# A change to a kernel

A Trainium2 kernel in raw Bass for eight cores. Each change is traced through the code before it is run; then its result is given, and at the end why.

## The reference

~~~python
import math
import jax, jax.numpy as jnp
from jax import lax
import numpy as np
D_MODEL = 2048
BATCH = 4
SEQ = 4096
DEPTH = 1
CHUNK = 64
Q_BLOCK = 128
EPS = 1e-6
NEG_INF = -1e30
ROPE_THETA = 10000.0
MLA_HEADS = 8
Q_LORA = 512
KV_LORA = 256
QK_NOPE = 128
QK_ROPE = 64
V_HEAD = 128
MLA_WIDTH = MLA_HEADS * V_HEAD
FOX_HEADS = 8
FOX_HEAD_DIM = 128
FOX_WIDTH = FOX_HEADS * FOX_HEAD_DIM
MIX_WIDTH = MLA_WIDTH + FOX_WIDTH
IN_SPLITS = (Q_LORA, KV_LORA, QK_ROPE, FOX_WIDTH, FOX_WIDTH, FOX_WIDTH, FOX_HEADS)
IN_DIM = sum(IN_SPLITS)
FFN_HIDDEN = ((8 * D_MODEL // 3 + 255) // 256) * 256
kernel_name = "hybrid_mla_fox_parallel_heads"
def rms_norm(x, g):
    xf = x.astype(jnp.float32)
    y = xf * lax.rsqrt(jnp.mean(xf * xf, axis=-1, keepdims=True) + EPS)
    return y.astype(x.dtype) * g
def apply_rope(x, cos, sin):
    half = x.shape[-1] // 2
    x1, x2 = x[..., :half], x[..., half:]
    return jnp.concatenate([x1 * cos - x2 * sin, x2 * cos + x1 * sin], axis=-1)
def block_attention(q, k, v, scale, causal_unit, log_decay=None):
    B, H, S, _ = q.shape
    dv = v.shape[-1]
    n_blocks = S // Q_BLOCK
    key_unit = jnp.arange(S) // causal_unit
    def one_block(i):
        start = i * Q_BLOCK
        q_i = lax.dynamic_slice_in_dim(q, start, Q_BLOCK, axis=2)
        t = start + jnp.arange(Q_BLOCK)
        s = jnp.einsum('bhqd,bhkd->bhqk', q_i, k).astype(jnp.float32) * scale
        if log_decay is not None:
            c_i = lax.dynamic_slice_in_dim(log_decay, start, Q_BLOCK, axis=2)
            s = s + c_i[..., :, None] - log_decay[..., None, :]
        allowed = key_unit[None, :] <= (t // causal_unit)[:, None]
        s = jnp.where(allowed, s, NEG_INF)
        p = jax.nn.softmax(s, axis=-1).astype(v.dtype)
        return jnp.einsum('bhqk,bhkd->bhqd', p, v)
    out = lax.map(one_block, jnp.arange(n_blocks))
    return out.transpose(1, 2, 0, 3, 4).reshape(B, H, S, dv)
def setup_inputs(seed: int = 0) -> dict:
    key = jax.random.key(seed)
    ks = jax.random.split(key, 20)
    def nrm(k, shape, fan_in):
        return jax.random.normal(k, shape, jnp.float32) * fan_in ** -0.5
    def gain(k, shape):
        return 1.0 + 0.02 * jax.random.normal(k, shape, jnp.float32)
    x = jax.random.normal(ks[0], (BATCH, SEQ, D_MODEL), jnp.float32)
    offset = jax.random.randint(ks[1], (BATCH,), 0, 4096, dtype=jnp.int32)
    positions = (jnp.arange(SEQ, dtype=jnp.int32)[None, :] + offset[:, None]).astype(jnp.int32)
    return {
        "x": x,
        "positions": positions,
        "g_attn_norm": gain(ks[2], (DEPTH, D_MODEL)),
        "w_in": nrm(ks[3], (DEPTH, D_MODEL, IN_DIM), D_MODEL),
        "b_forget": jax.random.uniform(ks[4], (DEPTH, FOX_HEADS), jnp.float32, 1.0, 4.0),
        "g_q_lat": gain(ks[5], (DEPTH, Q_LORA)),
        "w_uq": nrm(ks[6], (DEPTH, Q_LORA, MLA_HEADS * (QK_NOPE + QK_ROPE)), Q_LORA),
        "g_kv_lat": gain(ks[7], (DEPTH, KV_LORA)),
        "w_ukv": nrm(ks[8], (DEPTH, KV_LORA, MLA_HEADS * (QK_NOPE + V_HEAD)), KV_LORA),
        "g_out_mla": gain(ks[9], (DEPTH, MLA_WIDTH)),
        "g_out_fox": gain(ks[10], (DEPTH, FOX_WIDTH)),
        "w_out": nrm(ks[11], (DEPTH, MIX_WIDTH, D_MODEL), MIX_WIDTH),
        "g_ffn_norm": gain(ks[12], (DEPTH, D_MODEL)),
        "w_gate": nrm(ks[13], (DEPTH, D_MODEL, FFN_HIDDEN), D_MODEL),
        "w_up": nrm(ks[14], (DEPTH, D_MODEL, FFN_HIDDEN), D_MODEL),
        "w_down": nrm(ks[15], (DEPTH, FFN_HIDDEN, D_MODEL), FFN_HIDDEN),
        "g_final_norm": gain(ks[16], (D_MODEL,)),
    }
def reference(x, positions, g_attn_norm, w_in, b_forget, g_q_lat, w_uq, g_kv_lat,
              w_ukv, g_out_mla, g_out_fox, w_out, g_ffn_norm, w_gate, w_up, w_down,
              g_final_norm):
    B, S, _ = x.shape
    inv_freq = ROPE_THETA ** (-jnp.arange(0, QK_ROPE, 2, dtype=jnp.float32) / QK_ROPE)
    ang = positions.astype(jnp.float32)[..., None] * inv_freq
    cos = jnp.cos(ang)[:, :, None, :].astype(x.dtype)
    sin = jnp.sin(ang)[:, :, None, :].astype(x.dtype)
    split_idx = list(np.cumsum(IN_SPLITS)[:-1])
    for l in range(DEPTH):
        h = rms_norm(x, g_attn_norm[l])
        proj = h @ w_in[l]
        q_lat, kv_lat, k_rope, fq, fk, fv, f_logit = jnp.split(proj, split_idx, axis=-1)
        q = (rms_norm(q_lat, g_q_lat[l]) @ w_uq[l]).reshape(B, S, MLA_HEADS, QK_NOPE + QK_ROPE)
        q_nope, q_pe = q[..., :QK_NOPE], q[..., QK_NOPE:]
        q_pe = apply_rope(q_pe, cos, sin)
        kv = (rms_norm(kv_lat, g_kv_lat[l]) @ w_ukv[l]).reshape(B, S, MLA_HEADS, QK_NOPE + V_HEAD)
        k_nope, v_mla = kv[..., :QK_NOPE], kv[..., QK_NOPE:]
        k_pe = apply_rope(k_rope[:, :, None, :], cos, sin)
        k_pe = jnp.broadcast_to(k_pe, (B, S, MLA_HEADS, QK_ROPE))
        q_mla = jnp.concatenate([q_nope, q_pe], axis=-1).transpose(0, 2, 1, 3)
        k_mla = jnp.concatenate([k_nope, k_pe], axis=-1).transpose(0, 2, 1, 3)
        v_mla = v_mla.transpose(0, 2, 1, 3)
        o_mla = block_attention(q_mla, k_mla, v_mla, 1.0 / math.sqrt(QK_NOPE + QK_ROPE), CHUNK)
        o_mla = o_mla.transpose(0, 2, 1, 3).reshape(B, S, MLA_WIDTH)
        q_fox = fq.reshape(B, S, FOX_HEADS, FOX_HEAD_DIM).transpose(0, 2, 1, 3)
        k_fox = fk.reshape(B, S, FOX_HEADS, FOX_HEAD_DIM).transpose(0, 2, 1, 3)
        v_fox = fv.reshape(B, S, FOX_HEADS, FOX_HEAD_DIM).transpose(0, 2, 1, 3)
        log_f = jax.nn.log_sigmoid(f_logit.astype(jnp.float32) + b_forget[l].astype(jnp.float32))
        c = jnp.cumsum(log_f.transpose(0, 2, 1), axis=-1)
        o_fox = block_attention(q_fox, k_fox, v_fox, 1.0 / math.sqrt(FOX_HEAD_DIM), 1, c)
        o_fox = o_fox.transpose(0, 2, 1, 3).reshape(B, S, FOX_WIDTH)
        mixed = jnp.concatenate([rms_norm(o_mla, g_out_mla[l]), rms_norm(o_fox, g_out_fox[l])], axis=-1)
        x = x + mixed @ w_out[l]
        h2 = rms_norm(x, g_ffn_norm[l])
        x = x + (jax.nn.silu(h2 @ w_gate[l]) * (h2 @ w_up[l])) @ w_down[l]
    return rms_norm(x, g_final_norm)
~~~

## The kernel

This version passes the check below. Parts that the changes do not touch are left out, as marked.

~~~python
import contextlib
import math
import numpy as np
import concourse.bass as bass
import concourse.mybir as mybir
from concourse.bass_utils import run_bass_kernel_spmd
F32 = mybir.dt.float32
BF16 = mybir.dt.bfloat16
I32 = mybir.dt.int32
U8 = mybir.dt.uint8
AF = mybir.ActivationFunctionType
ALU = mybir.AluOpType
AX = mybir.AxisListType
D = 2048
S = 4096
NB = 32
NO = 16
FF = 5632
NCH = FF // 128
# ... lines 20 to 24 left out
ARENA_BYTES = 211968
# ... lines 26 to 37 left out
class Prog:
# ... lines 39 to 45 left out
    def op(self, eng, fn, reads=(), writes=(), dma_sem=None):
# ... lines 47 to 70 left out
        for b in reads:
            rl = self.state[b][1]
            if dma_sem is None:
                for i_ in range(len(rl)):
                    if rl[i_].eng == eng and rl[i_].dma_sem is None:
# ... lines 76 to 87 left out
    def emit(self):
        nc = self.nc
        sem_names = set()
        for e in ENGS:
            for o in self.ops[e]:
                if o.dma_sem is not None:
                    sem_names.add("d_" + o.dma_sem)
        sem_names = sorted(sem_names)
        all_names = ["e_" + e for e in ENGS] + sem_names
        with contextlib.ExitStack() as st:
            sems = {n: st.enter_context(nc.semaphore(n)) for n in all_names}
            cnt = {n: 0 for n in all_names}
            for e in ENGS:
                for o in self.ops[e]:
                    if o.dma_sem is not None:
                        n = "d_" + o.dma_sem
# ... lines 104 to 138 left out
class Arena:
    def __init__(self, P, arena_ap):
        self.P = P
# ... lines 142 to 147 left out
        self.cap = ARENA_BYTES
    def alloc(self, name, shape, dt, parts=128):
        self.uid += 1
        name = "%s#%d" % (name, self.uid)
        n = 1
        for s in shape:
            n *= s
        size = (n * _DTSZ[dt] + 63) // 64 * 64
        off = self.top
        self.top += size
        self.peak = max(self.peak, self.top)
        assert self.top <= self.cap, ("SBUF arena overflow", name, self.top)
        inh = []
        for (nm, o, s) in self.dead:
            if o < off + size and off < o + s:
                inh.extend(self.P.touch.get(nm, {}).values())
        self.P.inherit[name] = inh
        self.live.append((name, off, size))
        v = self.a[0:parts, off:off + n * _DTSZ[dt]].bitcast(dt)
        if len(shape) == 2:
            v = v.rearrange("p (a b) -> p a b", a=shape[0])
        elif len(shape) == 3:
            v = v.rearrange("p (a b c) -> p a b c", a=shape[0], b=shape[1])
        return name, v
    def at(self, name, shape, dt, off):
        self.uid += 1
        name = "%s#%d" % (name, self.uid)
        n = 1
        for s in shape:
            n *= s
        size = n * _DTSZ[dt]
        assert off % 64 == 0 and off + size <= ARENA_BYTES, (name, off, size)
        inh = []
        for (nm, o, s) in self.dead + self.live:
            if o < off + size and off < o + s:
                inh.extend(self.P.touch.get(nm, {}).values())
        self.P.inherit[name] = inh
        self.dead.append((name, off, size))
        v = self.a[:, off:off + size].bitcast(dt)
        if len(shape) == 2:
            v = v.rearrange("p (a b) -> p a b", a=shape[0])
        elif len(shape) == 3:
            v = v.rearrange("p (a b c) -> p a b c", a=shape[0], b=shape[1])
        return name, v
    def mark(self):
        return (self.top, len(self.live))
    def release(self, mark):
        top, nl = mark
        self.dead.extend(self.live[nl:])
        del self.live[nl:]
        self.top = top
def build_program():
    nc = bass.Bass("TRN2", target_bir_lowering=False)
    def din(name, shape, dt=F32):
        return nc.dram_tensor(name, list(shape), dt, kind="ExternalInput").ap()
    xT = din("xT", [8, 128, 16, 512])
    x_own = din("x_own", [S // 2, D])
# ... lines 205 to 214 left out
    w_out = din("w_out", [D, D])
    w_gate = din("w_gate", [D, FF])
    w_up = din("w_up", [D, FF])
    w_down = din("w_down", [FF, D])
# ... lines 219 to 223 left out
    g_fin = din("g_fin", [D])
# ... lines 225 to 229 left out
    dlt_d = din("c_dlt", [128, 2 * NO])
    maskM_d = din("c_maskM", [128, 512])
    maskF_d = din("c_maskF", [128, 512])
    out_d = nc.dram_tensor("out", [S // 2, D], F32, kind="ExternalOutput").ap()
    def scratch(name, shape, dt=BF16):
        return nc.dram_tensor(name, list(shape), dt, kind="Internal").ap()
    KTM = scratch("s_ktm", [8, 128, S])
    KTF = scratch("s_ktf", [8, 128, S])
    VM = scratch("s_vm", [S, 1024])
    VF = scratch("s_vf", [S, 1024])
    QTN = scratch("s_qtn", [8, 128, S // 2])
    QTP = scratch("s_qtp", [8, 64, S // 2])
    QTF = scratch("s_qtf", [8, 128, S // 2])
    OTS = scratch("s_ots", [16, 128, S // 2])
    KPE = scratch("s_kpe", [64, S])
    ROPE = scratch("s_rope", [3, 32, S], F32)
# ... lines 246 to 251 stand in the diff
        banks = [ps_all[:, i * 512:(i + 1) * 512] for i in range(8)]
        P = Prog(nc)
        A = Arena(P, arena_t[:])
        BK = [("ps", i) for i in range(8)]
        def bf_bank(i):
            return banks[i][:].bitcast(BF16).rearrange("p (a b) -> p a b", a=8)
        def dma(q, out, in_, reads, writes, sem):
            return P.op(q, lambda e: e.dma_start(out=out, in_=in_), reads=reads, writes=writes, dma_sem=sem)
        def mm(out, lhsT, rhs, start, stop, reads, writes):
            return P.op("pe", lambda e: e.matmul(out, lhsT=lhsT, rhs=rhs, start=start, stop=stop), reads=reads, writes=writes)
        def tr(out, in_, reads, writes):
            return P.op("pe", lambda e: e.transpose(out=out, in_=in_, identity=identb), reads=list(reads) + [k_identb], writes=writes)
        def act(out, in_, func, reads, writes, bias=None, scale=None, accum=None):
            kw = {}
            if bias is not None:
                kw["bias"] = bias
            if scale is not None:
                kw["scale"] = scale
            if accum is not None:
                kw["accum_out"] = accum
            return P.op("act", lambda e: e.activation(out=out, in_=in_, func=func, **kw), reads=reads, writes=writes)
        def amul(out, in_, c, reads, writes):
            return P.op("act", lambda e: e.mul(out=out, in_=in_, mul=c), reads=reads, writes=writes)
        def tcopy(eng, out, in_, reads, writes):
            if eng == "act":
                return P.op("act", lambda e: e.copy(out=out, in_=in_), reads=reads, writes=writes)
            return P.op(eng, lambda e: e.tensor_copy(out=out, in_=in_), reads=reads, writes=writes)
        def tt(eng, out, in0, in1, op, reads, writes):
            return P.op(eng, lambda e: e.tensor_tensor(out=out, in0=in0, in1=in1, op=op), reads=reads, writes=writes)
# ... lines 281 to 284 left out
        def stt(eng, out, in0, scalar, in1, op0, op1, reads, writes):
            return P.op(eng, lambda e: e.scalar_tensor_tensor(out=out, in0=in0, scalar=scalar, in1=in1, op0=op0, op1=op1), reads=reads, writes=writes)
        def memset(eng, ap, val, writes):
            return P.op(eng, lambda e: e.memset(ap, val), writes=writes)
# ... lines 289 to 294 left out
        k_epsb, epsb = A.alloc("epsb", [1], F32)
        k_oneb, oneb = A.alloc("oneb", [1], F32)
        k_hpib, hpib = A.alloc("hpib", [1], F32)
        k_rsa, rstd_att = A.alloc("rstd_att", [NO * 2], F32)
# ... lines 299 to 305 left out
        def rsqrt_mean(ssq_ap, k_ssq, n_feat, out_ap, k_out, width):
            o = cnt_sm[0] % 2
            cnt_sm[0] += 1
            lnv = lnv_all[:, o * 32:o * 32 + width]
            act(lnv, ssq_ap, AF.Ln, [k_ssq, k_epsb], [(k_lnv, o)], bias=epsb, scale=1.0 / n_feat)
            act(out_ap, lnv, AF.Exp, [(k_lnv, o)], [k_out], scale=-0.5)
# ... lines 312 to 360 left out
        k_wkl, wkl = A.alloc("wkl", [16, 384], BF16)
        off_kl = A.live[-1][1]
        k_wvf, wvf = A.alloc("wvf", [16, 1032], BF16)
        k_wql, wql = A.alloc("wql", [16, 512], BF16)
        off_ql = A.live[-1][1]
        k_wfq, wfq = A.alloc("wfq", [8, 16, 128], BF16)
        off_fq = A.live[-1][1]
        k_wfk, wfk = A.alloc("wfk", [8, 16, 128], BF16)
        off_fk = A.live[-1][1]
        k_hT, hT = A.alloc("hT", [2, 16, 512], BF16)
        off_h1 = A.live[-1][1] + 16384
        k_xs, xs = A.alloc("xs", [2, 4, 512], F32)
        off_xs = A.live[-1][1]
        k_sq, sq = A.alloc("sq", [2, 4, 512], BF16)
        off_sq = A.live[-1][1]
# ... lines 376 to 559 left out
        q0 = [lambda: st0.__setitem__("ql", u_ql(0)), lambda: u_Q(0, 0), lambda: u_qln(0, st0["ql"])]
        q0 += [lambda h=h: u_Q(0, h) for h in range(1, 8)]
        weave(q0, prep_units(2))
# ... lines 563 to 565 left out
        for f in lu[:6]:
            f()
        o_ = off_kl
        k_wkn, wkn = A.at("wkn", [2, 1024], BF16, o_)
        k_wkv, wkv = A.at("wkv", [2, 1024], BF16, o_ + 4096)
        k_wuqn, wuqn = A.at("wuqn", [4, 1024], BF16, o_ + 8192)
# ... lines 572 to 590 stand in the diff
        k_negc, negc = A.at("negc", [NB, 8], F32, o_ + 4608)
        k_maskF, maskF = A.at("maskF", [2, 2, 128], BF16, o_ + 5632)
        k_maskM, maskM = A.at("maskM", [2, 2, 128], F32, o_ + 7680)
        k_osb, osb = A.at("osb", [2, 4, 129], F32, o_ + 9728)
        k_rcb, rcb = A.at("rcb", [2, 4], F32, o_ + 13888)
        k_of, of32 = A.at("of32", [512], F32, o_ + 14336)
        o_ = off_xs
        k_trif, trif = A.at("trif", [128], F32, o_)
        k_onesf, onesf = A.at("onesf", [128], F32, o_ + 512)
        k_z, z = A.at("z", [NB, 8], F32, o_ + 1024)
        k_l, lpos = A.at("lpos", [NB, 8], F32, o_ + 2048)
        k_tb, tbc = A.at("tbc", [NB, 8], F32, o_ + 3072)
        k_pre, pre = A.at("pre", [NB, 8], F32, o_ + 4096)
        k_ps, psum_ = A.at("pairs", [NO, 8], F32, o_ + 5120)
# ... lines 605 to 613 stand in the diff
        dma("sp", maskM, maskM_d.rearrange("p (a b c) -> p a b c", a=2, b=2), [], [k_maskM], "c3")
        flog_keys = [(k_flog, n) for n in range(NB)]
        tt("dve", z, flog, bfg.unsqueeze(1).broadcast_to([128, NB, 8]), ALU.add, flog_keys + [k_bfg], [k_z])
        ts("dve", z, z, -80.0, None, ALU.max, None, [k_z], [k_z])
        act(lpos, z, AF.Exp, [k_z], [k_l], scale=-1.0)
        act(lpos, lpos, AF.Ln, [k_l, k_oneb], [k_l], bias=oneb, scale=1.0)
# ... lines 620 to 625 left out
        def c_chain1():
            lflat = lpos.rearrange("p n h -> p (n h)")
            bt, bo = nbank(), nbank()
            mm(banks[bt][:, 0:256], trif, lflat, True, True, [k_trif, k_l], [BK[bt]])
            mm(banks[bo][:, 0:256], onesf, lflat, True, True, [k_onesf, k_l], [BK[bo]])
            tcopy("dve", tbc.rearrange("p n h -> p (n h)"), banks[bo][:, 0:256], [BK[bo]], [k_tb])
# ... lines 632 to 642 left out
            for g in range(4):
                tt("dve", biasg[:, g], negc, Sx[:, 4 * g:4 * g + 1, :].broadcast_to([128, NB, 8]), ALU.subtract, [k_negc] + sxk, [(k_bg, g)])
                tt("dve", rel[:, :, 4 * g:4 * g + 4], Sx[:, 4 * g:4 * g + 1, :].broadcast_to([128, 4, 8]).rearrange("p i h -> p h i"),
                   negc[:, 8 * g:8 * g + 4, :].rearrange("p i h -> p h i"), ALU.subtract, [k_negc] + sxk, [(k_rel, g)])
            act(wrel.rearrange("p a h -> p h a"), rel, AF.Exp, [(k_rel, g) for g in range(4)], [k_wr])
        def c_chain2():
            b = nbank()
            P.op("pe", lambda e: e.transpose(out=banks[b][:, 0:128], in_=rel.rearrange("p h a -> p (h a)"), identity=identf),
                 reads=[(k_rel, g) for g in range(4)] + [k_identf], writes=[BK[b]])
            tcopy("dve", relT, banks[b][:, 0:128], [BK[b]], [k_relT])
            dma("sp", CB, relT, [k_relT], ["CB"], "cb")
# ... lines 654 to 657 left out
            f()
        c_chain2()
        o_ = off_fk
        k_cb, cb = A.at("cb", [2, S // 2], F32, o_)
        k_Q1, QT1 = A.at("QT1", [S // 2], BF16, o_ + 16384)
# ... lines 663 to 674 stand in the diff
        dma("sp", gout, g_out.partition_broadcast(128), [], [k_gout], "c12")
        memset("dve", kpeT[64:128, :], 0.0, [(k_kpeT, "z")])
        for sl in range(2):
            memset("dve", QP[64:128, sl, :], 0.0, [(k_QP, sl, "z")])
        VM_v = VM.rearrange("(n p) c -> p n c", p=128)
        VF_v = VF.rearrange("(n p) c -> p n c", p=128)
        HORD = list(range(8, 16)) + list(range(8))
        def head_loads(q, hi):
            if hi >= 16:
                return
            hh = HORD[hi]
            fox = hh >= 8
            h = hh % 8
            sl = hi % 2
            sx = q[0]
            kq, QT = QTs[sl]
# ... lines 691 to 700 stand in the diff
            else:
                dma(q, QP[0:64, sl, :], QTP[h], [("QTP", h // 2, g) for g in range(4)], [(k_QP, sl)], "QP%d%s" % (sl, sx))
        head_loads("pool", 0)
        head_loads("pool", 1)
        dma("pool", kpeT[0:64, :], KPE, [("KPE", t) for t in range(NT)], [k_kpeT], "kpe")
# ... lines 706 to 721 left out
        def m_qp(g, c, half):
# ... lines 723 to 726 left out
            dst, kd = ((qa, k_qa), (qb, k_qb))[half]
# ... lines 728 to 771 left out
        for hi, hh in enumerate(HORD):
            for g in (3, 2, 1, 0):
                ul = [(m, 0) for m in range(4 * g)] + [(4 * g + i, i) for i in range(4)]
                lst_ = []
                for (m, i) in ul:
                    dia = m >= 4 * g
# ... lines 778 to 786 left out
        for u in units:
# ... lines 788 to 791 left out
            u["pslot"] = slot_ % 8
# ... lines 793 to 795 left out
        def pks(u):
            return [(k_PT, u["pslot"] + j) for j in range(len(u["tys"]))]
        def t_qk(u):
            sl = u["hi"] % 2
            fox = u["hh"] >= 8
            kq, QT = QTs[sl]
            W = 512 - 128 * u["i"]
            q0 = u["g"] * 512 + 128 * u["i"]
# ... lines 804 to 810 stand in the diff
                    mm(banks[b][:, 0:W], kpeT[:, n * 128:(n + 1) * 128], QP[:, sl, q0:q0 + W], False, True,
                       [k_kpeT, (k_kpeT, "z"), (k_QP, sl), (k_QP, sl, "z")], [BK[b]])
        def t_sm(u):
            fox = u["hh"] >= 8
            h = u["hh"] % 8
            sl = u["hi"] % 2
            W = 512 - 128 * u["i"]
            q0 = u["g"] * 512 + 128 * u["i"]
            nt = len(u["tys"])
            s, p = u["slot"], u["pslot"]
            par = u["i"] % 2
            if fox:
                ty = u["tys"][0]
                n = blk_n(u["m"], ty)
                if u["dia"]:
                    tt("dve", banks[s][:, 0:W], banks[s][:, 0:W], cb[:, sl, q0:q0 + W], ALU.add, [BK[s], (k_cb, sl)], [BK[s]])
                act(PT[:, p, 0:W], banks[s][:, 0:W], AF.Exp, [BK[s], (k_bg, u["g"])], [(k_PT, p)], bias=biasg[:, u["g"], n, h:h + 1], scale=1.0)
            else:
                sv = ps_all[:, s * 512:(s + 2) * 512].rearrange("p (o q) -> p o q", o=2)
                if u["dia"]:
                    tt("dve", sv[:, :, 0:128], sv[:, :, 0:128], maskM[:, par], ALU.add, bks(u) + [k_maskM], bks(u))
                act(PT[:, p:p + 2, 0:W], sv[:, :, 0:W], AF.Exp, bks(u), pks(u))
# ... lines 833 to 835 left out
        def t_pv(u, step):
            hi, hh, g, i = u["hi"], u["hh"], u["g"], u["i"]
            sl = hi % 2
            fox = hh >= 8
            gs = gcount[0] % 2
            two = fox and g > 0
            if two and u["fdia"]:
                for j in range(2):
                    a = 4 * g + 2 * j
                    tt("dve", osb[:, gs, 2 * j:2 * j + 2, :], banks[4 + j][:, 0:258].rearrange("p (q d) -> p q d", q=2),
                       wrel[:, a:a + 2, hh - 8:hh - 7].broadcast_to([128, 2, 129]), ALU.mult, [BK[4 + j], k_wr], [(k_osb, gs, j)])
            for j, ty in enumerate(u["tys"]):
# ... lines 848 to 856 stand in the diff
            for j in range(2):
                bv = banks[4 + j][:, 0:258].rearrange("p (q d) -> p q d", q=2)
                if two:
                    tt("dve", osb[:, gs, 2 * j:2 * j + 2, :], bv, osb[:, gs, 2 * j:2 * j + 2, :], ALU.add, [BK[4 + j], (k_osb, gs, j)], [(k_osb, gs, j)])
                else:
                    tcopy("dve", osb[:, gs, 2 * j:2 * j + 2, :], bv, [BK[4 + j]], [(k_osb, gs, j)])
            ok = [(k_osb, gs, 0), (k_osb, gs, 1)]
            of3 = of32.rearrange("p (q d) -> p q d", q=4)
            os3 = osq.rearrange("p (q d) -> p q d", q=4)
            P.op("dve", lambda e, o=rcb[:, gs].unsqueeze(2), i_=osb[:, gs, :, 128:129]: e.reciprocal(out=o, in_=i_), reads=ok, writes=[(k_rcb, gs)])
            tt("dve", of3, osb[:, gs, :, 0:128], rcb[:, gs].unsqueeze(2).broadcast_to([128, 4, 128]), ALU.mult, ok + [(k_rcb, gs)], [k_of])
            tt("dve", obf[:, gs], of3, gout[:, hh * 128:(hh + 1) * 128].unsqueeze(1).broadcast_to([128, 4, 128]), ALU.mult, [k_of, k_gout], [(k_obf, gs)])
            tt("dve", osq, of32, of32, ALU.mult, [k_of], [k_sq2])
            P.op("dve", lambda e, o=ssq_att[:, 4 * g:4 * g + 4, hh]: e.tensor_reduce(out=o, in_=os3, axis=AX.X, op=ALU.add),
                 reads=[k_sq2], writes=[(k_ssa, g, hh)])
            def do_tr():
                b = fbank()
                bv = bf_bank(b)
# ... lines 875 to 885 stand in the diff
            for ty in u["tys"]:
                c += (W / 2.4 + 3) * (1 if u["hh"] >= 8 else 2) + (W // 128) * 57
            return c
# ... lines 889 to 894 stand in the diff
        nfox = sum(1 for u in units if u["hh"] >= 8)
        for step in range(U + 8):
            if step < U:
                t_qk(units[step])
                t_sm(units[step])
            if step == nfox:
                todo = range(nfox - 4, nfox)
            else:
                todo = [step - (4 if step < nfox else 2)]
            for v in todo:
                if 0 <= v < U and (step <= nfox or v >= nfox):
                    t_pv(units[v], step)
            while events and events[0][0] <= step:
                events.pop(0)[1]()
            if step < nfox:
                credit += act_cost(units[step]) - pe_cost(units[step])
                while fi < len(filler) and filler[fi][0] <= credit:
                    credit -= filler[fi][0]
                    filler[fi][1]()
                    fi += 1
            if step == nfox - 9:
# ... lines 916 to 1044 stand in the diff
    for j in range(8):
        r += [4 * j, 4 * j + 3] if par == 0 else [4 * j + 1, 4 * j + 2]
    return r
def key_order(par):
    ow, ot = own_blocks(par), own_blocks(1 - par)
    r = []
    for g in range(4):
        r += ow[4 * g:4 * g + 4] + ot[4 * g:4 * g + 4]
    return r
def _consts(par):
    ob, tb = own_blocks(par), own_blocks(1 - par)
# ... lines 1056 to 1058 left out
    dlt = np.zeros((2, NO), np.float32)
    for a in range(NO):
        dlt[0, a] = float(tb[a] < ob[a])
# ... lines 1062 to 1131 left out
~~~

## The check

Each version is built for the chip and then run in the instruction-level simulator with its race detector on. The run must end, and the outputs must be finite and agree with the reference within bounds. A version can fail by a data race, a semaphore race, a deadlock, NaN or inf, wrong values, a read of memory that it has not written, or a refusal by the build. The simulator fills memory that was never written with NaN and refuses most reads of bytes that still belong to an earlier tile.

## Change 1, to the kernel above

~~~diff
--- before.py
+++ after.py
@@ -246,6 +246,8 @@
     CB = scratch("s_cb", [128, 128], F32)
     KVN = scratch("s_kvn", [8, 128, 2, 512])
     QNT = scratch("s_qnt", [4, 128, 4, 512])
+    X1S = scratch("s_x1", [NO, 128, D], F32)
+    H2S = scratch("s_h2", [8, 128, 16, 128])
     with contextlib.ExitStack() as es:
         arena_t = es.enter_context(nc.sbuf_tensor("arena", [128, ARENA_BYTES], U8))
         ps_all = es.enter_context(nc.psum_tensor("bank", [128, 4096], F32))[:]
@@ -572,19 +574,25 @@
         k_wuqp, wuqp = A.at("wuqp", [4, 1024], BF16, o_ + 16384)
         k_kvn, kvn = A.at("kvn", [8, 2, 512], BF16, o_ + 24576)
         k_qnt, qnt = A.at("qnt", [4, 4, 512], BF16, o_ + 40960)
-        k_KT, KT = A.at("KT", [2, S], BF16, o_ + 57344)
-        k_V, V = A.at("V", [2, NB, 130], BF16, o_ + 73728)
-        k_Q0, QT0 = A.at("QT0", [S // 2], BF16, o_ + 90368)
+        kKT, KTb, kV, Vb = [], [], [], []
+        for sl in range(2):
+            k_, t_ = A.at("KT%d" % sl, [S], BF16, o_ + 57344 + sl * 20608)
+            kKT.append(k_)
+            KTb.append(t_)
+            k_, t_ = A.at("V%d" % sl, [NB, 130], BF16, o_ + 65536 + sl * 20608)
+            kV.append(k_)
+            Vb.append(t_)
+        k_Q0, QT0 = A.at("QT0", [S // 2], BF16, o_ + 73856)
         dma("pool", wkn, w_kn, [], [k_wkn], "wkn")
         dma("pool", wkv, w_kv, [], [k_wkv], "wkv")
         dma("pool", wuqn, w_uqn, [], [k_wuqn], "wuqn")
         dma("pool", wuqp, w_uqp, [], [k_wuqp], "wuqp")
         for t in range(NT):
-            dma("pool", kvn[:, t], KVN[t], [("KVN", t)], [(k_kvn, t)], "kvn%d" % t)
+            dma("pool", kvn[:, t], KVN[t], [("KVN", t)], [(k_kvn, t)], "wfq%d" % t)
         for g in range(4):
             dma("pool", qnt[:, g], QNT[g], [("QNT", g)], [(k_qnt, g)], "qnt%d" % g)
         for sl in range(2):
-            memset("dve", V[:, sl, :, 128:130], 1.0, [(k_V, sl, "ones")])
+            memset("dve", Vb[sl][:, :, 128:130], 1.0, [(kV[sl], "ones")])
         o_ = off_h1
         k_bg, biasg = A.at("biasg", [4, NB, 8], F32, o_)
         k_wr, wrel = A.at("wrel", [NO, 8], F32, o_ + 4096)
@@ -605,9 +613,6 @@
         k_Sx, Sx = A.at("Sx", [NO, 8], F32, o_ + 5632)
         k_rel, rel = A.at("rel", [8, NO], F32, o_ + 6144)
         k_relT, relT = A.at("relT", [128], F32, o_ + 6656)
-        k_sq2, osq = A.at("osq", [512], F32, o_ + 7168)
-        k_cq, cq = A.at("cq", [2, 512], F32, o_ + 9216)
-        k_obf, obf = A.at("obf", [2, 4, 128], BF16, o_ + 13312)
         dma("sp", trif, tri_d, [], [k_trif], "c2")
         dma("sp", onesf, ones_d, [], [k_onesf], "c2")
         dma("pool", maskF, maskF_d.rearrange("p (a b c) -> p a b c", a=2, b=2), [], [k_maskF], "c4")
@@ -663,12 +668,15 @@
         k_QP, QP = A.at("QP", [2, S // 2], BF16, o_ + 20480)
         k_gout, gout = A.at("gout", [D], F32, o_ + 28672)
         k_PT, PT = A.at("PT", [8, 512], BF16, o_ + 36864)
-        k_stg, stg = A.at("stg", [4, 512], BF16, o_ + 45056)
+        k_sq2, osq = A.at("osq", [512], F32, o_ + 45056)
+        k_obf, obf = A.at("obf", [2, 4, 128], BF16, o_ + 47104)
         o_ = off_sq
         k_OTh, OTh = A.at("OTh", [2, S // 2], BF16, o_)
-        k_vs2, vs2 = A.at("vs2", [2, 1024], BF16, o_ + 8192)
-        k_qa, qa = A.at("qa", [512], F32, o_ + 12288)
-        k_qb, qb = A.at("qb", [512], F32, o_ + 14336)
+        k_stg, stg = A.at("stg", [4, 512], BF16, off_xs)
+        k_vs2, vs2 = A.at("vs2", [2, 1024], BF16, off_xs + 4096)
+        k_cq, cq = A.at("cq", [2, 512], F32, off_xs + 8192)
+        k_qa, qa = A.at("qa", [512], F32, off_xs + 12288)
+        k_qb, qb = A.at("qb", [512], F32, off_xs + 14336)
         k_ssa, ssq_att = A.at("ssq_att", [NO, 16], F32, o_ + 16384)
         k_kpeT, kpeT = A.at("kpeT", [S], BF16, o_ + 17408)
         QTs = ((k_Q0, QT0), (k_Q1, QT1))
@@ -691,10 +699,10 @@
             KTsrc, Vsrc, Qsrc = (KTF, VF_v, QTF) if fox else (KTM, VM_v, QTN)
             ktag, vtag, qtag = ("KTF", "VF", "QTF") if fox else ("KTM", "VM", "QTN")
             for i in range(4):
-                dma(q, KT[:, sl, i * 1024:(i + 1) * 1024], KTsrc[h][:, i * 1024:(i + 1) * 1024],
-                    [(ktag, h, 2 * i), (ktag, h, 2 * i + 1)], [(k_KT, sl, i)], "KT%d_%d%s" % (sl, i, sx))
-                dma(q, V[:, sl, i * 8:(i + 1) * 8, 0:128], Vsrc[:, i * 8:(i + 1) * 8, h * 128:(h + 1) * 128],
-                    [(vtag, n) for n in range(i * 8, (i + 1) * 8)], [(k_V, sl, i)], "V%d_%d%s" % (sl, i, sx))
+                dma(q, KTb[sl][:, i * 1024:(i + 1) * 1024], KTsrc[h][:, i * 1024:(i + 1) * 1024],
+                    [(ktag, h, 2 * i), (ktag, h, 2 * i + 1)], [(kKT[sl], i)], "KT%d_%d%s" % (sl, i, sx))
+                dma(q, Vb[sl][:, i * 8:(i + 1) * 8, 0:128], Vsrc[:, i * 8:(i + 1) * 8, h * 128:(h + 1) * 128],
+                    [(vtag, n) for n in range(i * 8, (i + 1) * 8)], [(kV[sl], i)], "V%d_%d%s" % (sl, i, sx))
             dma(q, QT, Qsrc[h], [(qtag, h, g) for g in range(4)], [kq], "QT%d%s" % (sl, sx))
             if fox:
                 dma(q, cb[:, sl], CB[h * 16:(h + 1) * 16].rearrange("a t -> (a t)").partition_broadcast(128), ["CB"], [(k_cb, sl)], "cbl%d%s" % (sl, sx))
@@ -804,7 +812,7 @@
             for j, ty in enumerate(u["tys"]):
                 n = blk_n(u["m"], ty)
                 b = u["slot"] + j
-                mm(banks[b][:, 0:W], KT[:, sl, n * 128:(n + 1) * 128], QT[:, q0:q0 + W], True, fox and not u["dia"], [(k_KT, sl, n // 8), kq], [BK[b]])
+                mm(banks[b][:, 0:W], KTb[sl][:, n * 128:(n + 1) * 128], QT[:, q0:q0 + W], True, fox and not u["dia"], [(kKT[sl], n // 8), kq], [BK[b]])
                 if fox and u["dia"]:
                     mm(banks[b][:, 0:128], identb, maskF[:, u["i"] % 2, ty], False, True, [k_identb, k_maskF], [BK[b]])
                 if not fox:
@@ -848,9 +856,9 @@
                 n = blk_n(u["m"], ty)
                 for q in range(i, 4):
                     b = obank(q)
-                    mm(banks[b][:, (q % 2) * 129:(q % 2) * 129 + 129], PT[:, u["pslot"] + j, (q - i) * 128:(q - i + 1) * 128], V[:, sl, n, 0:129],
+                    mm(banks[b][:, (q % 2) * 129:(q % 2) * 129 + 129], PT[:, u["pslot"] + j, (q - i) * 128:(q - i + 1) * 128], Vb[sl][:, n, 0:129],
                        (u["first"] or two and u["fdia"]) and j == 0 and q % 2 == 0, j == len(u["tys"]) - 1 and q in u["stops"],
-                       [(k_PT, u["pslot"] + j), (k_V, sl, n // 8), (k_V, sl, "ones")], [BK[b]])
+                       [(k_PT, u["pslot"] + j), (kV[sl], n // 8), (kV[sl], "ones")], [BK[b]])
             if not u["last"]:
                 return
             gcount[0] += 1
@@ -875,11 +883,10 @@
                 for q in range(4):
                     tr(bv[:, q, :], obf[:, gs, q], [(k_obf, gs)], [BK[b]])
                 tcopy("dve", OTh[:, sl, g * 512:(g + 1) * 512], bv[:, 0:4, :].rearrange("p a b -> p (a b)"), [BK[b]], [(k_OTh, sl, g)])
-                if g == 0:
-                    dma("sp", OTS[hh], OTh[:, sl], [(k_OTh, sl, g_) for g_ in range(4)], [("OTS", hh)], "OTh%d" % sl)
+                dma("sp", OTS[hh][:, g * 512:(g + 1) * 512], OTh[:, sl, g * 512:(g + 1) * 512], [(k_OTh, sl, g)], [("OTS", hh, g)], "OTh%d_%d" % (sl, g))
             events.append((step + (6 if fox else 4), do_tr))
             if g == 0:
-                head_loads("sp", hi + 2)
+                head_loads("pool", hi + 2)
         def pe_cost(u):
             W = 512 - 128 * u["i"]
             c = 0
@@ -889,6 +896,39 @@
         def act_cost(u):
             W = 512 - 128 * u["i"]
             return 240 + 0.833 * W * len(u["tys"])
+        w_out_v = w_out.rearrange("(c p) n -> p c n", p=128)
+        OTS_v = OTS.rearrange("c d t -> d c t")
+        k_wo, wo = [], []
+        GORD = (3, 2, 1, 0)
+        k_OTg, OTg = [], []
+        k_xr, xr = [], []
+        k_gffn, gffn = None, None
+        def pre_wo():
+            for ct in range(4):
+                k_, t_ = A.at("wo%d" % ct, [16, 512], BF16, off_kl + ct * 16384 if ct < 3 else off_fk)
+                k_wo.append(k_)
+                wo.append(t_)
+                for q in range(4):
+                    dma("pool", t_[:, q * 4:(q + 1) * 4, :], w_out_v[:, q * 4:(q + 1) * 4, ct * 512:(ct + 1) * 512], [], [(k_, q)], ("wkl%d" % q, "wvf%d" % q, "wfk%d" % q, "wfk%d" % (4 + q))[ct])
+            for r in range(3):
+                k_, t_ = A.at("xr%d" % r, [D], F32, (off_xs, off_xs + 8192, off_sq + 8192)[r])
+                k_xr.append(k_)
+                xr.append(t_)
+                x_load(r)
+        def x_load(bi):
+            a = GORD[bi // 4] * 4 + bi % 4
+            r = bi % 3
+            dma("sp", xr[r], x_own[a * 128:(a + 1) * 128, :], [], [(k_xr[r], ct) for ct in range(4)], "xr%d" % r)
+        def ot_load(gi):
+            g = GORD[gi]
+            sl = gi % 2
+            if gi < 2:
+                k_, t_ = A.at("OTg%d" % sl, [16, 512], BF16, off_kl + 57344 + sl * 20608)
+                k_OTg.append(k_)
+                OTg.append(t_)
+            for i in range(2):
+                dma("pool", OTg[sl][:, i * 8:(i + 1) * 8, :], OTS_v[:, i * 8:(i + 1) * 8, g * 512:(g + 1) * 512],
+                    [("OTS", c, g) for c in range(i * 8, (i + 1) * 8)], [(k_OTg[sl], i)], "OTg%d_%d" % (sl, i))
         gcount = [0]
         fi, credit = 0, 0.0
         U = len(units)
@@ -916,129 +956,163 @@
                 while fi < len(filler):
                     filler[fi][1]()
                     fi += 1
+            if step == nfox + 20:
+                pre_wo()
+            if step == U - 30:
+                ot_load(0)
         while events:
             events.pop(0)[1]()
+        ot_load(1)
         A.release(p1_mark)
         A.release(attn_mark)
-        A.cap = ARENA_BYTES
-        k_ssum, ssum = A.alloc("ssum", [NO * 2], F32)
-        ssa_keys = [(k_ssa, g, hh) for g in range(4) for hh in range(16)]
-        P.op("dve", lambda e: e.tensor_reduce(out=ssum, in_=ssq_att.rearrange("p a (g h) -> p (a g) h", g=2), axis=AX.X, op=ALU.add),
-             reads=ssa_keys, writes=[k_ssum])
-        rsqrt_mean(ssum, k_ssum, 1024, rstd_att, k_rsa, NO * 2)
-        k_gffn, gffn = A.alloc("gffn", [D], F32)
-        k_gfin, gfin = A.alloc("gfin", [D], F32)
+        k_ssum, ssum = A.alloc("ssum", [4, 8], F32)
+        k_ss2, ss2 = A.alloc("ss2", [NO], F32)
+        k_rs2, rs2 = A.alloc("rs2", [NO], F32)
+        k_ss3, ss3 = A.alloc("ss3", [NO], F32)
+        k_rs3, rs3 = A.alloc("rs3", [NO], F32)
+        k_gffn, gffn = A.at("gffn", [D], F32, off_kl + 49152)
         dma("sp", gffn, g_ffn.partition_broadcast(128), [], [k_gffn], "c13")
-        dma("sp", gfin, g_fin.partition_broadcast(128), [], [k_gfin], "c14")
-        k_x1, x1 = A.alloc("x1", [8, D], F32)
-        k_h2T, h2T = A.alloc("h2T", [16, 1024], BF16)
-        k_ss2, ss2 = A.alloc("ss2", [8], F32)
-        k_rs2, rs2 = A.alloc("rs2", [8], F32)
-        k_ss3, ss3 = A.alloc("ss3", [8], F32)
-        k_rs3, rs3 = A.alloc("rs3", [8], F32)
-        OTS_v = OTS.rearrange("c d t -> d c t")
-        w_out_v = w_out.rearrange("(c p) n -> p c n", p=128)
+        k_h2T, h2T = A.at("h2T", [16, 1024], BF16, off_fk + 16384)
+        k_hn2, hn2 = A.at("hn2", [2, D], BF16, off_sq + 17408)
+        k_h2s, h2s = A.at("h2s", [2, 16, 128], BF16, off_sq)
+        k_w, wgu = [], []
+        for o in (off_h1, off_h1 + 4096, off_h1 + 8192, off_h1 + 12288, off_kl + 73856, off_sq + 25600):
+            k_, t_ = A.at("wgu", [16, 128], BF16, o)
+            k_w.append(k_)
+            wgu.append(t_)
         w_gate_v = w_gate.rearrange("(k p) n -> p k n", p=128)
         w_up_v = w_up.rearrange("(k p) n -> p k n", p=128)
+        NG = NCH // 4
+        def gu_load(c):
+            for j, wv in enumerate((w_gate_v, w_up_v)):
+                sl = 2 * (c % 3) + j
+                cc = c % NCH
+                dma("pool", wgu[sl], wv[:, :, cc * 128:(cc + 1) * 128], [], [k_w[sl]], "wgu%d" % sl)
+        uc = [0]
+        def out_mm(bi):
+            gi, i = bi // 4, bi % 4
+            a = GORD[gi] * 4 + i
+            g = GORD[gi]
+            ot, kot = OTg[gi % 2], k_OTg[gi % 2]
+            r = bi % 3
+            for ct in range(4):
+                bm, bf_ = ((0, 1), (2, 3), (4, 5))[uc[0] % 3]
+                uc[0] += 1
+                for c in range(16):
+                    b = bm if c < 8 else bf_
+                    mm(banks[b], ot[:, c, i * 128:(i + 1) * 128], wo[ct][:, c, :], c % 8 == 0, c % 8 == 7, [(kot, c // 8), (k_wo[ct], c // 4)], [BK[b]])
+                xs_ = xr[r][:, ct * 512:(ct + 1) * 512]
+                stt("dve", xs_, banks[bm], rstd_att[:, 2 * a:2 * a + 1], xs_, ALU.mult, ALU.add, [BK[bm], (k_rsa, g), (k_xr[r], ct)], [(k_xr[r], ct)])
+                stt("dve", xs_, banks[bf_], rstd_att[:, 2 * a + 1:2 * a + 2], xs_, ALU.mult, ALU.add, [BK[bf_], (k_rsa, g), (k_xr[r], ct)], [(k_xr[r], ct)])
+        def norm2(bi):
+            r, s_ = bi % 3, bi % 2
+            xk = [(k_xr[r], ct) for ct in range(4)]
+            dma("sp", X1S[bi], xr[r], xk, [("X1S", bi)], "x1s%d" % r)
+            act(hn2[:, s_], xr[r], AF.Square, xk, [(k_hn2, s_), (k_ss2, bi)], accum=ss2[:, bi:bi + 1])
+            rsqrt_mean(ss2[:, bi:bi + 1], (k_ss2, bi), D, rs2[:, bi:bi + 1], (k_rs2, bi), 1)
+            stt("dve", hn2[:, s_], xr[r], rs2[:, bi:bi + 1], gffn, ALU.mult, ALU.mult, xk + [(k_rs2, bi), k_gffn, (k_hn2, s_)], [(k_hn2, s_)])
+            if bi + 3 < NO:
+                x_load(bi + 3)
+        def norm2_tr(bi):
+            s_ = bi % 2
+            for half in range(2):
+                tb = 6 + half
+                bv = bf_bank(tb)
+                for kq in range(8):
+                    k = half * 8 + kq
+                    tr(bv[:, kq, :], hn2[:, s_, k * 128:(k + 1) * 128], [(k_hn2, s_)], [BK[tb]])
+                if bi < 8:
+                    dst, kd = h2T[:, half * 8:(half + 1) * 8, bi * 128:(bi + 1) * 128], (k_h2T, bi, half)
+                else:
+                    dst, kd = h2s[:, s_, half * 8:(half + 1) * 8, :], (k_h2s, s_, half)
+                tcopy("act" if half == 0 else "dve", dst, bv, [BK[tb]], [kd])
+            if bi >= 8:
+                dma("sp", H2S[bi - 8], h2s[:, s_], [(k_h2s, s_, 0), (k_h2s, s_, 1)], [("H2S", bi - 8)], "h2s%d" % s_)
+        for bi in range(NO):
+            if bi % 4 == 0:
+                g = GORD[bi // 4]
+                P.op("dve", lambda e, o=ssum[:, g], i_=ssq_att[:, 4 * g:4 * g + 4].rearrange("p a (q h) -> p (a q) h", q=2): e.tensor_reduce(out=o, in_=i_, axis=AX.X, op=ALU.add),
+                     reads=[(k_ssa, g, hh) for hh in range(16)], writes=[(k_ssum, g)])
+                rsqrt_mean(ssum[:, g], (k_ssum, g), 1024, rstd_att[:, 8 * g:8 * g + 8], (k_rsa, g), 8)
+            out_mm(bi)
+            if bi == 3:
+                ot_load(2)
+            if bi == 7:
+                ot_load(3)
+                for c in range(3):
+                    gu_load(c)
+            if bi >= 1:
+                norm2_tr(bi - 1)
+            norm2(bi)
+        k_x1, x1 = A.at("x1", [8, D], F32, off_kl)
+        k_wd, wd = A.at("wd", [8, D], BF16, off_kl + 78080)
+        k_aT, aT = A.at("aT", [2, 4, 1024], BF16, off_xs)
+        k_sg, sgt = A.at("sgt", [2, 512], F32, off_kl + 65536)
+        k_sq5, sq5 = A.at("sq5", [D], BF16, off_kl + 69632)
+        k_gfin, gfin = A.at("gfin", [D], F32, off_sq + 17408)
+        ucnt = [0]
+        dcnt = [0]
+        def wd_load(c):
+            cc = c % NCH
+            dma("pool", wd[:, c % 8, :], w_down[cc * 128:(cc + 1) * 128, :], [], [(k_wd, c % 8)], "wd%d" % (c % 8))
+        def ffn_unit(tg, c, tt_):
+            sl = 2 * (c % 3)
+            h2keys = [(k_h2T, i, hf) for i in range(tt_ * 4, tt_ * 4 + 4) for hf in range(2)]
+            bg, bu = ((0, 1), (2, 3), (4, 5))[ucnt[0] % 3]
+            ss = ucnt[0] % 2
+            ucnt[0] += 1
+            for j, b in enumerate((bg, bu)):
+                for k in range(16):
+                    mm(banks[b], wgu[sl + j][:, k, :], h2T[:, k, tt_ * 512:(tt_ + 1) * 512], k == 0, k == 15, [k_w[sl + j]] + h2keys, [BK[b]])
+            act(sgt[:, ss], banks[bg], AF.Silu, [BK[bg]], [(k_sg, ss)])
+            ga = (c // 4) % 2
+            tt("dve", aT[:, ga, c % 4, tt_ * 512:(tt_ + 1) * 512], sgt[:, ss], banks[bu], ALU.mult, [(k_sg, ss), BK[bu]], [(k_aT, ga, c % 4, tt_)])
+        def down(cs_, i):
+            for ct in range(4):
+                bk = 6 + dcnt[0] % 2
+                dcnt[0] += 1
+                for ci, c in enumerate(cs_):
+                    ga = (c // 4) % 2
+                    mm(banks[bk], aT[:, ga, c % 4, i * 128:(i + 1) * 128], wd[:, c % 8, ct * 512:(ct + 1) * 512], ci == 0, ci == len(cs_) - 1,
+                       [(k_aT, ga, c % 4, i // 4), (k_wd, c % 8)], [BK[bk]])
+                xs_ = x1[:, i, ct * 512:(ct + 1) * 512]
+                tt("dve", xs_, banks[bk], xs_, ALU.add, [BK[bk], (k_x1, i, ct)], [(k_x1, i, ct)])
+        def final(tg, i):
+            bi = tg * 8 + i
+            a = GORD[bi // 4] * 4 + bi % 4
+            xk = [(k_x1, i, ct) for ct in range(4)]
+            act(sq5, x1[:, i, :], AF.Square, xk, [k_sq5, (k_ss3, bi)], accum=ss3[:, bi:bi + 1])
+            rsqrt_mean(ss3[:, bi:bi + 1], (k_ss3, bi), D, rs3[:, bi:bi + 1], (k_rs3, bi), 1)
+            stt("dve", x1[:, i, :], x1[:, i, :], rs3[:, bi:bi + 1], gfin, ALU.mult, ALU.mult, xk + [(k_rs3, bi), k_gfin], xk)
+            dma("sp", out_d[a * 128:(a + 1) * 128, :], x1[:, i, :], xk, [("out", a)], "xo%d" % i)
+        def x1_load(tg):
+            for i in range(8):
+                dma("sp", x1[:, i, :], X1S[tg * 8 + i], [("X1S", tg * 8 + i)], [(k_x1, i, ct) for ct in range(4)], "xo%d" % i)
+        x1_load(0)
         for tg in range(2):
-            mo = A.mark()
-            k_OTg, OTg = A.alloc("OTg", [16, 1024], BF16)
-            k_wo, wo = A.alloc("wo", [2, 16, 512], BF16)
-            k_hn2, hn2 = A.alloc("hn2", [2, D], BF16)
-            k_sq4, sq4 = A.alloc("sq4", [D], BF16)
-            for i in range(4):
-                dma("sp", OTg[:, i * 4:(i + 1) * 4, :], OTS_v[:, i * 4:(i + 1) * 4, tg * 1024:(tg + 1) * 1024],
-                    [("OTS", c) for c in range(i * 4, (i + 1) * 4)], [(k_OTg, i)], "OTg%d" % i)
+            c0 = tg * NCH
+            for g in range(NG):
+                for cg in range(4):
+                    c = c0 + 4 * g + cg
+                    wd_load(c)
+                    for tt_ in range(2):
+                        ffn_unit(tg, c, tt_)
+                    if c + 3 < 2 * NCH:
+                        gu_load(c + 3)
+                    if c == 0:
+                        norm2_tr(NO - 1)
+                        dma("sp", gfin, g_fin.partition_broadcast(128), [], [k_gfin], "c14")
+                if 1 <= g < NG - 1:
+                    for i in range(8):
+                        down(range(c0 + 4 * g - 4, c0 + 4 * g), i)
+            if tg == 0:
+                for i in range(8):
+                    dma("sp", h2T[:, :, i * 128:(i + 1) * 128], H2S[i], [("H2S", i)], [(k_h2T, i, 0), (k_h2T, i, 1)], "h2l%d" % i)
             for i in range(8):
-                a = tg * 8 + i
-                dma("sp", x1[:, i, :], x_own[a * 128:(a + 1) * 128, :], [], [(k_x1, i, ct) for ct in range(4)], "xo%d" % i)
-            uc = 0
-            for ct in range(4):
-                ws = ct % 2
-                for q in range(4):
-                    dma("pool", wo[:, ws, q * 4:(q + 1) * 4, :], w_out_v[:, q * 4:(q + 1) * 4, ct * 512:(ct + 1) * 512], [], [(k_wo, ws, q)], "wo%d_%d" % (ws, q))
-                for i in range(8):
-                    a = tg * 8 + i
-                    bm, bf_ = ((0, 1), (2, 3), (4, 5))[uc % 3]
-                    uc += 1
-                    for c in range(8):
-                        mm(banks[bm][:, 0:512], OTg[:, c, i * 128:(i + 1) * 128], wo[:, ws, c, :], c == 0, c == 7, [(k_OTg, c // 4), (k_wo, ws, c // 4)], [BK[bm]])
-                    for c in range(8, 16):
-                        mm(banks[bf_][:, 0:512], OTg[:, c, i * 128:(i + 1) * 128], wo[:, ws, c, :], c == 8, c == 15, [(k_OTg, c // 4), (k_wo, ws, c // 4)], [BK[bf_]])
-                    xs = x1[:, i, ct * 512:(ct + 1) * 512]
-                    stt("dve", xs, banks[bm][:, 0:512], rstd_att[:, 2 * a:2 * a + 1], xs, ALU.mult, ALU.add, [BK[bm], k_rsa, (k_x1, i, ct)], [(k_x1, i, ct)])
-                    stt("dve", xs, banks[bf_][:, 0:512], rstd_att[:, 2 * a + 1:2 * a + 2], xs, ALU.mult, ALU.add, [BK[bf_], k_rsa, (k_x1, i, ct)], [(k_x1, i, ct)])
-            for i in range(8):
-                act(sq4, x1[:, i, :], AF.Square, [(k_x1, i, ct) for ct in range(4)], [k_sq4, (k_ss2, i)], accum=ss2[:, i:i + 1])
-            k_l2, lnv2 = A.alloc("lnv2", [8], F32)
-            act(lnv2, ss2, AF.Ln, [(k_ss2, i) for i in range(8)] + [k_epsb], [k_l2], bias=epsb, scale=1.0 / D)
-            act(rs2, lnv2, AF.Exp, [k_l2], [k_rs2], scale=-0.5)
-            for i in range(8):
-                s = i % 2
-                stt("dve", hn2[:, s], x1[:, i, :], rs2[:, i:i + 1], gffn, ALU.mult, ALU.mult, [(k_x1, i, ct) for ct in range(4)] + [k_rs2, k_gffn], [(k_hn2, s)])
-                for half in range(2):
-                    tb = 6 + half
-                    bv = bf_bank(tb)
-                    for kq in range(8):
-                        k = half * 8 + kq
-                        tr(bv[:, kq, :], hn2[:, s, k * 128:(k + 1) * 128], [(k_hn2, s)], [BK[tb]])
-                    tcopy("act" if half == 0 else "dve", h2T[:, half * 8:(half + 1) * 8, i * 128:(i + 1) * 128], bv, [BK[tb]], [(k_h2T, i, half)])
-            A.release(mo)
-            mf = A.mark()
-            k_wg, wg = A.alloc("wg", [3, 16, 128], BF16)
-            k_wu, wu = A.alloc("wu", [3, 16, 128], BF16)
-            k_wd, wd = A.alloc("wd", [8, D], BF16)
-            k_aT, aT = A.alloc("aT", [2, 4, 1024], BF16)
-            k_sg, sgt = A.alloc("sgt", [2, 512], F32)
-            h2keys = [[(k_h2T, i, hf) for i in range(tt_ * 4, tt_ * 4 + 4) for hf in range(2)] for tt_ in range(2)]
-            ucnt = [0]
-            dcnt = [0]
-            def ffn_units(g):
-                for cg in range(4):
-                    c = g * 4 + cg
-                    w3 = c % 3
-                    dma("pool", wg[:, w3], w_gate_v[:, :, c * 128:(c + 1) * 128], [], [(k_wg, w3)], "wg%d" % w3)
-                    dma("pool", wu[:, w3], w_up_v[:, :, c * 128:(c + 1) * 128], [], [(k_wu, w3)], "wu%d" % w3)
-                    dma("pool", wd[:, c % 8, :], w_down[c * 128:(c + 1) * 128, :], [], [(k_wd, c % 8)], "wd%d" % (c % 8))
-                    for tt_ in range(2):
-                        bg, bu = ((0, 1), (2, 3), (4, 5))[ucnt[0] % 3]
-                        ss = ucnt[0] % 2
-                        ucnt[0] += 1
-                        for k in range(16):
-                            mm(banks[bg][:, 0:512], wg[:, w3, k, :], h2T[:, k, tt_ * 512:(tt_ + 1) * 512], k == 0, k == 15, [(k_wg, w3)] + h2keys[tt_], [BK[bg]])
-                        for k in range(16):
-                            mm(banks[bu][:, 0:512], wu[:, w3, k, :], h2T[:, k, tt_ * 512:(tt_ + 1) * 512], k == 0, k == 15, [(k_wu, w3)] + h2keys[tt_], [BK[bu]])
-                        act(sgt[:, ss], banks[bg][:, 0:512], AF.Silu, [BK[bg]], [(k_sg, ss)])
-                        tt("dve", aT[:, g % 2, cg, tt_ * 512:(tt_ + 1) * 512], sgt[:, ss], banks[bu][:, 0:512], ALU.mult, [(k_sg, ss), BK[bu]], [(k_aT, g % 2, cg, tt_)])
-            def ffn_down(g):
-                for i in range(8):
-                    for ct in range(4):
-                        bk = 6 + dcnt[0] % 2
-                        dcnt[0] += 1
-                        for cg in range(4):
-                            c = g * 4 + cg
-                            mm(banks[bk][:, 0:512], aT[:, g % 2, cg, i * 128:(i + 1) * 128], wd[:, c % 8, ct * 512:(ct + 1) * 512], cg == 0, cg == 3,
-                               [(k_aT, g % 2, cg, i // 4), (k_wd, c % 8)], [BK[bk]])
-                        xs = x1[:, i, ct * 512:(ct + 1) * 512]
-                        tt("dve", xs, banks[bk][:, 0:512], xs, ALU.add, [BK[bk], (k_x1, i, ct)], [(k_x1, i, ct)])
-            NG = NCH // 4
-            for g in range(NG + 1):
-                if g < NG:
-                    ffn_units(g)
-                if g >= 1:
-                    ffn_down(g - 1)
-            k_sq5, sq5 = A.alloc("sq5", [D], BF16)
-            for i in range(8):
-                act(sq5, x1[:, i, :], AF.Square, [(k_x1, i, ct) for ct in range(4)], [k_sq5, (k_ss3, i)], accum=ss3[:, i:i + 1])
-            k_l3, lnv3 = A.alloc("lnv3", [8], F32)
-            act(lnv3, ss3, AF.Ln, [(k_ss3, i) for i in range(8)] + [k_epsb], [k_l3], bias=epsb, scale=1.0 / D)
-            act(rs3, lnv3, AF.Exp, [k_l3], [k_rs3], scale=-0.5)
-            for i in range(8):
-                a = tg * 8 + i
-                xk = [(k_x1, i, ct) for ct in range(4)]
-                stt("dve", x1[:, i, :], x1[:, i, :], rs3[:, i:i + 1], gfin, ALU.mult, ALU.mult, xk + [k_rs3, k_gfin], xk)
-                dma("sp", out_d[a * 128:(a + 1) * 128, :], x1[:, i, :], xk, [("out", a)], "xo%d" % i)
-            A.release(mf)
+                down(range(c0 + NCH - 8, c0 + NCH), i)
+                final(tg, i)
+            if tg == 0:
+                x1_load(1)
         return finish()
 def own_blocks(par):
     r = []
~~~

### Trace

1. Hunks, in order.
- Adds DRAM scratch X1S and H2S.
- Splits KT and V into KT0/V0 and KT1/V1; QT0 moves to off_kl+73856; the kvn loads take semaphore names `wfq%d`.
- Drops osq, cq and obf from the xs area. osq and obf go to off_fk+45056 and +47104; stg, vs2, cq, qa and qb go to off_xs.
- head_loads, t_qk and t_pv index the new lists.
- The OTS store becomes one per (hh, g), with key `("OTS", hh, g)` and semaphore `OTh%d_%d`; later head loads move from sp to pool.
- New pre_wo, x_load and ot_load run inside the attention loop at `nfox + 20` and `U - 30`.
- The output projection, norm 2 and FFN are rewritten over `A.at` buffers.

2. KT/V layout, relative to off_kl. KT0 is 57344 to 65536. V0 is 32·130·2 = 8320 bytes, to 73856. QT0 runs to 77952, KT1 to 86144 and V1 to 94464. wfk starts at 12288+33024+16384+32768 = 94464, so nothing spills into cb. The "ones" memset writes columns 128:130 under `(kV[sl], "ones")`, the key t_pv reads.

3. Semaphore sharing. Do the kvn loads on `wfq%d` mix queues? The original loaders are left out; the printed uses are all on pool. Head loads for hi 0 and 1 and for hi+2 are now all on pool, so one name stays on one queue. A reload of a slot waits for the PE reads of the earlier load, which had waited for that load.

4. Moves into off_xs. stg 0 to 4096, vs2 to 8192, cq to 12288, qa to 14336, qb to 16384. They cover trif through relT, the last of which ends at 7168. These `at` calls come after `c_chain2()` is traced, so the inherited list holds its accesses. osq and obf fill exactly the 4096 bytes of the old stg.

5. pre_wo at step nfox+20. wo0 to wo2 cover off_kl 0 to 49152, that is wkn, wkv, wuqn, wuqp, kvn and part of qnt. These are filler inputs, and fillers are flushed at `if step == nfox - 9`. wo3 covers cb, which is read only when `fox`; step nfox finishes the fox units. xr0 and xr1 cover stg through qb, again filler buffers; xr2 is off_sq+8192 to 16384, just below ssq_att. No live overlap appears.

6. ot_load(0) at `step == U - 30`: two questions, the destination and the source.
Destination: OTg0 is off_kl+57344 to 73728, over KT0 and V0, the slot of even hi. One MLA head has, per g, 4g + 4 entries of `ul`: 16, 12, 8 and 4. An MLA unit carries both types, since t_sm reads `sv` over two banks and writes `PT[:, p:p + 2]`. So a head is 40 units. The last head, hi = 15, starts at U-40, and hi = 14 gets its last t_pv at step U-39. Slot 0 is free at U-30.

7. Source: are all 16 `("OTS", c, 3)` written by then? `GORD[0]` is 3. Half i = 0 loads c 0 to 7. HORD ends with 7, so c = 7 is head hi = 15. Its g = 3 units are U-40 to U-25. For MLA `todo = [step - 2]`, so the last of them reaches t_pv at step U-23. `if not u["last"]: return` holds do_tr back until then, and do_tr is appended as `step + 4`, so it runs at U-19. Only do_tr issues `dma("sp", OTS[hh][:, g * 512:(g + 1) * 512], ...)`. At U-30 the last t_pv is unit U-32, the ninth of sixteen of g = 3.

8. So the pool DMA of OTg0 half 0 is traced eleven steps before the sp store of OTS[7][:, 1536:2048]. Could the tracker repair this? `for b in reads` looks at the state of a key at trace time; ("OTS", 7, 3) has no writer yet, so no wait on it can be formed. A later store that honours earlier readers would wait for this load, which fixes the wrong order rather than the right one. Could an older write have filled it? OTS is `Internal` scratch with no other printed writer, and each hh is visited once. Lines 778 to 786 that build units are left out, but the two-bank shape of t_sm leaves one unit per (m, i). Nothing reloads OTg0 for g = 3 afterwards: ot_load(2) replaces it with g = 1 after bi = 3. out_mm(0) to out_mm(3) multiply `ot[:, 7, ...]`, so the unwritten bytes feed x1 of those rows.

9. Other groups. ot_load(1), g = 2, comes after `while events`, so all stores are traced. ot_load(2) and (3) are later still. Only gi = 0 is early.

10. Tail overlaps. x1 (off_kl to +65536) covers wo0-2, gffn and half of OTg0, after all out_mm calls. wd is 78080 to 110848 and ends where wo3 ends. aT covers xr0 and xr1 after their X1S stores are traced. gfin covers hn2, but its `at` call precedes norm2_tr(15), so its inherited list misses those PE reads. Is it ordered? norm2_tr(15) ends with the H2S[7] store on sp, which waits for both tcopies, which wait for the transposes; gfin is issued next on sp, behind that wait. It closes. ssum and the ss/rs columns are allocated from attn_mark, whose position is left out.

11. FFN. With NG = 11, down runs for g 1 to 9 on groups 0 to 8, and the closing call covers chunks 36 to 43 with wd slots 4-7 and 0-3, and both aT slots. gu_load for tg 1 takes c%3 from the running index, as ffn_unit does. `xo%d` alternates load and store on sp, each waiting on the other through x1 keys. PSUM: pairs 0-5 for projections, 6 and 7 for transposes or down; out_mm starts its group with c%8 == 0 in separate banks, which fits the Trainium skill's PSUM rule that `first_mm` clears a whole bank's bits.

12. Weighing. The fault of steps 7 and 8 holds on every schedule: the first OTg load takes a 512-column slice of OTS for head 7 before anything has stored it. The simulator fills such memory with NaN, so a NaN in the rows of g = 3 is the consequence if the read itself is not refused. A race is less likely, as the late store should wait for the reader. The forecast is a failure by a read of never-written memory, with NaN as its other face.

Verdict before the run: it reads memory that it has not written, or goes out of bounds (chance of passing: 5 in 100).

### Result

The version produced NaN or inf.

~~~text
NonfiniteError: s_ots has 65536 nan elements, 12.5%
~~~

## Trying a fix

Step 7 found it. The 65536 NaN elements of `s_ots` are head 7's 128 by 512 slice for g = 3, one of the eight heads in half 0 (12.5%). `ot_load(0)` has to follow that head's `do_tr` at U-19, so its trigger step moves.

~~~diff
--- before.py
+++ after.py
@@ -959,5 +959,5 @@
             if step == nfox + 20:
                 pre_wo()
-            if step == U - 30:
+            if step == U - 18:
                 ot_load(0)
         while events:
~~~

At U-18 every g = 3 store is traced, since events of a step run before this test, so the load finds its writers and waits for the sp stores. Slot 0 is still idle, and no space or count changes. The unit count rests on left-out lines, but 65536 and 12.5% match it. The rewritten tail never ran in this check: the position of `attn_mark` under `ssum` and the reused buffers could hide a second fault. Chance of passing: 85 in 100.

The patched version passed the check.

The pass confirms that U-18 lies behind every g = 3 store and that no second fault showed in this check. The patch cures the fault: the load now finds a writer for each key. It gives up twelve steps of the prefetch overlap, for half 1 too, although heads 8 to 15 were stored long before. An alternative is to move half 0 alone. The patched version was not run on a chip.

## Why change 1 failed

The rule that decides the case comes from `for b in reads`: a load is ordered only behind writers traced before it, so a load traced before its store does not wait for that store. Before the change, the `OTg` loads were traced after `while events:`, with every `OTS` store already issued by then, and that order protected them.

A chip would be harmed (not run): in the code nothing makes the load wait for the store, so the head 7 slice could bring in whatever the scratch held.

The trace in hindsight. The forecast of failure was right, and by the true cause: step 12 named a read of unwritten `OTS` with NaN as its other face, and NaN is what was reported. Steps 7 and 8 decided it, and both hold. Step 7 rested partly on the left-out lines that build `units`, and step 8 on a tracker partly left out; the reported count and share and the pass at U-18 support both. No race was reported, as step 12 expected. The patched version settles the overlaps of steps 4, 5 and 10 for the simulator only.

To carry over. When a load is hoisted into a software-pipelined loop whose tracker orders it only behind writers already traced, count the step at which the last store of each key it reads is issued, including deferred events, and compare it with the step of the load.
